# A change to a kernel

A Trainium2 kernel in Tile for eight cores. Each change is traced through the code before it is run; then its result is given, and at the end why.

## The inputs

From the reference program:

~~~python
D_MODEL = 1024
BATCH = 1
SEQ = 512
DEPTH = 2
CHUNK = 64
Q_BLOCK = 128
ROPE_THETA = 10000.0
EPS = 1e-6
NEG_INF = -1e30
A_HEADS = 8
A_KV_HEADS = 2
A_HEAD_DIM = 64
A_WINDOW = 128
A_WIN_CHUNKS = A_WINDOW // CHUNK
MLA_HEADS = 8
MLA_Q_RANK = 256
MLA_KV_RANK = 128
MLA_NOPE = 64
MLA_ROPE = 32
MLA_V = 64
FOX_HEADS = 8
FOX_HEAD_DIM = 64
N_BRANCH = 3
BRANCH_WIDTH = 512
P_HEADS = 8
P_NKEYS = 128
P_EXPERTS = P_NKEYS * P_NKEYS
P_DKEY = 128
P_HALF = P_DKEY // 2
P_TOPK = 16
P_TOKEN_BLOCK = 128
IN_SIZES = (A_HEADS * A_HEAD_DIM, A_KV_HEADS * A_HEAD_DIM, A_KV_HEADS * A_HEAD_DIM,
            MLA_Q_RANK, MLA_KV_RANK, MLA_ROPE,
            FOX_HEADS * FOX_HEAD_DIM, FOX_HEADS * FOX_HEAD_DIM, FOX_HEADS * FOX_HEAD_DIM, FOX_HEADS,
            N_BRANCH * D_MODEL)
IN_COLS = sum(IN_SIZES)
kernel_name = "hybrid_chunk_causal_swa_mla_fox_peer"
~~~

The reference program's inputs, by name, type and shape, before any split over the cores:

~~~text
x: bfloat16 [1, 512, 1024]
c: bfloat16 [1, 1024]
w_ada: bfloat16 [2, 1024, 6144]
b_ada: bfloat16 [2, 6144]
norm1_g: bfloat16 [2, 1024]
norm2_g: bfloat16 [2, 1024]
w_in: bfloat16 [2, 1024, 5800]
b_gate: bfloat16 [2, 3072]
b_forget: bfloat16 [2, 8]
swa_sink: bfloat16 [2, 8]
swa_qnorm: bfloat16 [2, 64]
swa_knorm: bfloat16 [2, 64]
mla_q_norm: bfloat16 [2, 256]
mla_w_q_up: bfloat16 [2, 256, 768]
mla_kv_norm: bfloat16 [2, 128]
mla_w_kv_up: bfloat16 [2, 128, 1024]
mla_qnorm: bfloat16 [2, 96]
mla_knorm: bfloat16 [2, 96]
fox_qnorm: bfloat16 [2, 64]
fox_knorm: bfloat16 [2, 64]
w_branch: bfloat16 [2, 3, 512, 1024]
w_out: bfloat16 [2, 1024, 1024]
peer_w_q: bfloat16 [2, 1024, 1024]
peer_sub_keys: bfloat16 [2, 2, 128, 64]
peer_u: bfloat16 [2, 16384, 1024]
peer_v: bfloat16 [2, 16384, 1024]
~~~

## The kernel

This version passes the check below. Parts that the changes do not touch are left out, as marked.

~~~python
import numpy as np
import ml_dtypes
import concourse.bass as bass
from concourse import mybir
A = mybir.AluOpType
AF = mybir.ActivationFunctionType
AX = mybir.AxisListType
BF = mybir.dt.bfloat16
F16 = mybir.dt.float16
F32 = mybir.dt.float32
U32 = mybir.dt.uint32
I32 = mybir.dt.int32
G8 = [list(range(8))]
CORES = ("core_a", "core_b", "hbm")
S = 512
H = 256
NEG = -1e30
EPS = 1e-6
def input_shard_spec():
    return {
        "x": (None, None, CORES),
        "norm1_g": (None, CORES),
        "norm2_g": (None, CORES),
        "b_forget": (None, CORES),
        "swa_sink": (None, CORES),
        "mla_w_q_up": (None, None, CORES),
        "mla_w_kv_up": (None, None, CORES),
        "w_branch": (None, None, None, CORES),
        "w_out": (None, None, CORES),
        "peer_u": (None, CORES, None),
        "peer_v": (None, CORES, None),
    }
def _consts():
    bf = ml_dtypes.bfloat16
    eye = np.eye(128, dtype=np.float32)
    p = np.arange(128)
    pos = np.arange(S, dtype=np.float32)
    def rope(dim):
        inv = (10000.0 ** (-np.arange(0, dim, 2, dtype=np.float32) / dim)).astype(np.float32)
        ang = pos[:, None] * inv[None, :]
        cs, sn = np.cos(ang).astype(np.float32), np.sin(ang).astype(np.float32)
        c = np.concatenate([cs, cs], 1)
        s = np.concatenate([-sn, sn], 1)
        t = np.stack([c, s], 0).reshape(2, 4, 128, dim)
        return np.ascontiguousarray(t.transpose(2, 0, 1, 3))
    causal = np.where(p[None, :] <= p[:, None], 0.0, NEG).astype(np.float32)
    chunk = np.where((p[None, :] // 64) <= (p[:, None] // 64), 0.0, NEG).astype(np.float32)
    j = np.arange(256)
    kc, qc = j[None, :] // 64, 2 + p[:, None] // 64
    swa = np.where((kc == qc) | (kc == qc - 1), 0.0, NEG).astype(np.float32)
    masks = np.concatenate([causal, chunk, swa], 1).astype(bf)
    f32 = np.concatenate([
        eye,
        (p[:, None] <= p[None, :]).astype(np.float32),
        np.ones((128, 128), np.float32),
    ], 1)
    f16 = np.concatenate([eye, np.broadcast_to(np.repeat(np.arange(128), 8)[None], (128, 1024)),
                          np.broadcast_to(np.repeat(np.arange(16), 32)[None], (128, 512))], 1).astype(np.float16)
    return dict(
        c_f32=np.ascontiguousarray(f32.astype(np.float32)),
        c_f16=np.ascontiguousarray(f16),
        c_bf=np.ascontiguousarray(np.concatenate([eye.astype(bf), np.ones((128, 128), bf), masks], 1)),
        c_ra=rope(64).reshape(128, -1),
        c_rb=rope(32).reshape(128, -1),
    )
def kernel(tc, ins, outs):
    nc = tc.nc
    out = outs[0]
    V, SC, PE, GP, SY = nc.vector, nc.scalar, nc.tensor, nc.gpsimd, nc.sync
    pid = nc.sync.partition_id()
    pid_a = nc.scalar.partition_id()
    hd = [nc.inline_tensor(v, name=k) for k, v in _consts().items()]
    w_in = ins["w_in"]
    from contextlib import ExitStack
    with ExitStack() as root:
        P0 = root.enter_context(tc.sbuf_pool(name="p0", bufs=1, reuse_waits="tile"))
        PS = root.enter_context(tc.psum_pool(name="ps", bufs=1))
        def pst(dt=F32, n=512, tag="m"):
            return PS.tile([128, n], dt, name="ps_" + tag, tag=tag, bufs={"m": 6, "u": 2}[tag])
        def T(name, shape, dt, bufs=1):
            return P0.tile(shape, dt, name=name, tag=name, bufs=bufs)
        RING = {"b8": (8192, 5), "b4": (4096, 6), "s2": (2312, 5), "s1": (1024, 7)}
        def R(tag, shape, dt):
            cap, bufs = RING[tag]
            raw = P0.tile([128, cap // 2], F16, name=tag, tag=tag, bufs=bufs)
            n = int(np.prod(shape[1:])) * (2 if dt in (F32, U32, I32) else 1)
            ap = raw[0:shape[0], 0:n]
            if dt != F16:
                ap = ap.bitcast(dt)
            if len(shape) == 2:
                return ap
            names = "abcd"[:len(shape) - 1]
            return ap.rearrange("p (" + " ".join(names) + ") -> p " + " ".join(names),
                                **{c: shape[1 + i] for i, c in enumerate(names[1:], 1)})
        def zs(z):
            return slice(z * H, (z + 1) * H)
        xin = R("s1", [128, 4, 128], BF)
        SY.dma_start(out=xin, in_=ins["x"][0].rearrange("(t p) d -> p t d", p=128))
        c32, c16, cbf = T("c32", [128, 384], F32), T("c16", [128, 1664], F16), T("cbf", [128, 768], BF)
        SC.dma_start(out=cbf[:], in_=hd[2][:, :])
        rows = T("rows", [30, 128], BF)
        SC.dma_start(out=rows[22:30, :], in_=ins["c"][0, :].rearrange("(k d) -> k d", k=8))
        SC.dma_start(out=rows[0:12, :], in_=ins["b_ada"].rearrange("l (m d) -> (l m) d", m=6)[:, bass.ds(pid_a * 128, 128)])
        SC.dma_start(out=c32[:], in_=hd[0][:, :])
        SC.dma_start(out=rows[12:14, :], in_=ins["norm1_g"][:, :])
        SC.dma_start(out=rows[14:16, :], in_=ins["norm2_g"][:, :])
        SC.dma_start(out=rows[16:22, :], in_=ins["b_gate"].rearrange("l (m d) -> (l m) d", m=3)[:, bass.ds(pid_a * 128, 128)])
        id32, tri, ones32 = c32[:, 0:128], c32[:, 128:256], c32[:, 256:384]
        id16 = c16[:, 0:128]
        iotaX = c16[:, 128:1152].rearrange("p (j t) -> p j t", t=8)
        iotaA = c16[:, 1152:1664].rearrange("p (a k) -> p a k", a=16)
        idbf, onesbf = cbf[:, 0:128], cbf[:, 128:256]
        m_causal, m_chunk, m_swa = cbf[:, 256:384], cbf[:, 384:512], cbf[:, 512:768]
        def coll_many(z, *items):
            with tc.collective(replica_groups=G8, shared_outs=[d for d, *_ in items], sems=len(items), stream=z) as cc:
                for i, (dst, src, pat, kind) in enumerate(items):
                    cc.remote_dma_broadcast_einops(dst, src, remote_sem=cc.sems[i], **{kind: pat})
                for i, (dst, *_) in enumerate(items):
                    cc.wait_inc(cc.sems[i], 16, acquire=[dst])
        def coll(z, dst, src, pat, kind="repeat"):
            coll_many(z, (dst, src, pat, kind))
        def rsqrt(ss, n, scale):
            w = T("nw", [128, 3, 64], F32, bufs=2)
            x, y, t = w[:, 0, 0:n], w[:, 1, 0:n], w[:, 2, 0:n]
            V.tensor_scalar(x, ss, scale, EPS, A.mult, A.add)
            V.tensor_scalar(t.bitcast(U32), x.bitcast(U32), 1, None, A.logical_shift_right)
            V.tensor_scalar(y.bitcast(I32), t.bitcast(I32), -1.0, 1597463007.0, A.mult, A.add)
            for _ in range(2):
                V.scalar_tensor_tensor(t, x, -0.5, y, A.mult, A.mult)
                V.tensor_tensor(t, t, y, A.mult)
                V.scalar_tensor_tensor(y, t, 1.5, y, A.add, A.mult)
            return y
        px = pst(BF, 1024)
        for t in range(4):
            PE.transpose(px[:, t * 128:(t + 1) * 128], xin[:, t, :], idbf)
        xT = T("xT", [128, S], F32)
        V.tensor_copy(xT[:], px[:, 0:512])
        anchors = {}
        def conditioning():
            pt = pst(BF, 1024)
            PE.transpose(pt[:, 0:30], rows[:, :], idbf[0:30, 0:30])
            rowT = T("rowT", [128, 30], F32)
            anchors["dve"] = V.tensor_copy(rowT[:], pt[:, 0:30]).ins.engine
            sg = T("sg", [128, 2, 8], F32)
            anchors["tanh"] = SC.activation(sg[:, 0], rowT[:, 22:30], AF.Tanh, scale=0.5).ins
            V.scalar_tensor_tensor(sg[:, 1], sg[:, 0], 1.0, rowT[:, 22:30], A.add, A.mult)
            V.tensor_scalar(sg[:, 1], sg[:, 1], 0.5, None, A.mult)
            V.tensor_scalar(rowT[:, 16:22], rowT[:, 16:22], 0.5, None, A.mult)
            chl = T("chl", [128, 8, 2], F16)
            V.tensor_copy(chl[:, :, 0], sg[:, 1])
            V.tensor_tensor(chl[:, :, 1], sg[:, 1], chl[:, :, 0], A.subtract)
            return rowT, chl
        def un_tile():
            return T("un", [128, 4, 1024], BF, bufs=2)
        acols = {}
        def ada_load(l, ms, after=None):
            if l == 0 and l not in acols:
                ws = [T("uT", [128, 8, 512], BF, bufs=4) for _ in range(2)]
                acols[l] = [ws[m // 2 and 1][:, :, (m - 2 * (m // 2 and 1)) * 128:(m - 2 * (m // 2 and 1) + 1) * 128] for m in range(6)]
            elif l not in acols:
                w = T("w16", [128, 8, 1024], BF)
                acols[l] = [w[:, :, m * 128:(m + 1) * 128] for m in range(6)]
            for m in ms:
                if after is not None:
                    GP.tensor_copy(acols[l][m][0:1, 0, 0:2], after)
                SY.dma_start(out=acols[l][m],
                             in_=ins["w_ada"][l].rearrange("(k p) c -> p k c", p=128)[:, :, bass.ds(pid * 128 + m * 1024, 128)])
        def ada(l, ms):
            m0, m1 = ms[0], ms[-1] + 1
            pm = pst()
            for m in ms:
                for k in range(8):
                    PE.matmul(pm[:, m * 2:m * 2 + 2], acols[l][m][:, k, :], chl[:, k, :], start=(k == 0), stop=(k == 7))
            if mods[l] is None:
                mods[l] = T(f"mod{l}", [128, 10], F32)
            md = mods[l]
            pm3 = pm[:, 0:12].rearrange("p (m c) -> p m c", c=2)
            V.tensor_reduce(md[:, m0:m1], pm3[:, m0:m1], axis=AX.X, op=A.add)
            V.tensor_tensor(md[:, m0:m1], md[:, m0:m1], rowT[:, l * 6 + m0:l * 6 + m1], A.add)
            for q, (sc, gr) in enumerate(((1, 12 + l), (4, 14 + l))):
                if sc in ms:
                    V.scalar_tensor_tensor(md[:, 6 + q:7 + q], md[:, sc:sc + 1], 1.0, rowT[:, gr:gr + 1], A.add, A.mult)
            if 2 in ms:
                V.tensor_scalar(md[:, 8:9], md[:, 2:3], 0.5, None, A.mult)
        def load_win(dst, l, c0, n):
            SY.dma_start(out=dst, in_=w_in[l].rearrange("(k p) c -> p k c", p=128)[:, :, bass.ds(c0, n)])
        W = {}
        def load_proj(l):
            wtl = T("w16", [128, 8, 1024], BF)
            wlat, wtok = wtl[:, :, 0:384], wtl[:, :, 384:801]
            SY.dma_start(out=wlat, in_=w_in[l].rearrange("(k p) c -> p k c", p=128)[:, :, 768:1152])
            load_win(wtok[:, :, 0:64], l, pid * 64, 64)
            load_win(wtok[:, :, 64:128], l, pid * 64 + 1184, 64)
            load_win(wtok[:, :, 128:192], l, (pid // 4) * 64 + 512, 64)
            load_win(wtok[:, :, 192:256], l, pid * 64 + 1696, 64)
            SY.dma_start(out=wtok[:, :, 256:288], in_=w_in[l].rearrange("(k p) c -> p k c", p=128)[:, :, 1152:1184])
            load_win(wtok[:, :, 288:289], l, pid + 2720, 1)
            load_win(wtok[:, :, 289:353], l, (pid // 4) * 64 + 640, 64)
            load_win(wtok[:, :, 353:417], l, pid * 64 + 2208, 64)
            wqup = T("wqup", [128, 2, 96], BF)
            SY.dma_start(out=wqup[:], in_=ins["mla_w_q_up"][l].rearrange("(k p) c -> p k c", p=128))
            wkvup = T("wkvup", [128, 128], BF)
            SY.dma_start(out=wkvup[:], in_=ins["mla_w_kv_up"][l])
            W.update(wlat=wlat, wtok=wtok, wqup=wqup, wkvup=wkvup)
        def load_gate(l, after=None):
            wgate = T("wgate", [128, 8, 384], BF)
            if after is not None:
                GP.tensor_copy(wgate[0:1, 0, 0:2], after)
            for i in range(3):
                load_win(wgate[:, :, i * 128:(i + 1) * 128], l, pid * 128 + 2728 + 1024 * i, 128)
            W.update(wgate=wgate)
        def load_mix(l, after=None):
            wb = T("wb", [64, 3, 8, 128], BF)
            if after is not None:
                GP.tensor_copy(wb[0:1, 0, 0, 0:2], after)
            for i in range(3):
                SY.dma_start(out=wb[:, i], in_=ins["w_branch"][l, i].rearrange("(r p) c -> p r c", p=64))
            wo = T("wo", [128, 8, 128], BF)
            SY.dma_start(out=wo[:], in_=ins["w_out"][l].rearrange("(k p) c -> p k c", p=128))
            W.update(wb=wb, wo=wo)
        def load_piece(dst, nme, l, b, after=None):
            if after is not None:
                GP.tensor_copy(dst[0:1, 0:4:2, 0:1].rearrange("p a b -> p (a b)"), after)
            for e in range(2):
                SY.dma_start(out=dst[:, 2 * e:2 * e + 2], in_=ins[nme][l].rearrange("(b e p) d -> b p e d", b=8, p=128)[2 * b + e])
        def last_on(engine):
            return next(i for i in reversed(nc.cur_bb.bb.instructions) if i.engine == engine)
        ssa_of = {}
        def sumsq(z):
            sq = R("s1", [128, H], F32)
            first = SC.activation(sq, xT[:, zs(z)], AF.Square)
            pss = pst()
            for t in range(2):
                PE.matmul(pss[:, t:t + 1], sq[:, t * 128:(t + 1) * 128], ones32[:, 0:1], start=True, stop=True)
            ssr = T("ssr", [128, 2], F32, bufs=2)
            V.tensor_copy(ssr[:], pss[:, 0:2])
            ssa = T("ssa", [128, 8, 2], F32, bufs=2)
            coll(("s", z), ssa[:], ssr[:], "R p f -> S p R f")
            ssa_of[z] = ssa
            return first
        def scaled(z, a):
            sst = T("sst", [128, 2], F32, bufs=2)
            V.tensor_reduce(sst[:], ssa_of[z][:].rearrange("p r f -> p f r"), axis=AX.X, op=A.add)
            r2 = rsqrt(sst[:], 2, 1.0 / 1024)
            anchors["rsqrt"] = last_on(anchors["dve"])
            r = pst()
            for t in range(2):
                PE.matmul(r[:, t * 128:(t + 1) * 128], r2[:, t:t + 1].broadcast_to([128, 128]), id32, start=True, stop=True)
            h = R("s1", [128, H], F32)
            V.scalar_tensor_tensor(h, xT[:, zs(z)], a, r[:, 0:H], A.mult, A.mult)
            return h
        hall, hown = {}, {}
        def norm1(l, z):
            md = mods[l]
            h = scaled(z, md[:, 6:7])
            hsl = R("s1", [128, 2, H], F16)
            V.tensor_scalar(hsl[:, 0], h, md[:, 0:1], None, A.add)
            V.scalar_tensor_tensor(hsl[:, 1], h, md[:, 0:1], hsl[:, 0], A.add, A.subtract)
            hown[z] = R("s1", [128, 8, 2, 32], F16)
            hall[z] = [R("b4", [128, 8, H], F16) for _ in range(2)]
            coll_many(("h", z), (hown[z], hsl.rearrange("p h (s t) -> p h s t", s=8), "R p h S t -> S p R h t", "rearrange"),
                      (hall[z][0], hsl[:, 0], "R p t -> S p R t", "repeat"),
                      (hall[z][1], hsl[:, 1], "R p t -> S p R t", "repeat"))
        def norm1_start():
            sq = R("s2", [128, S], F32)
            V.tensor_tensor(sq, xT[:], xT[:], A.mult)
            pss = pst()
            for t in range(4):
                PE.matmul(pss[:, t:t + 1], sq[:, t * 128:(t + 1) * 128], ones32[:, 0:1], start=True, stop=True)
            ssr = R("s1", [128, 4], F32)
            V.tensor_copy(ssr, pss[:, 0:4])
            ssa = R("s1", [128, 8, 4], F32)
            coll(("s", 0), ssa, ssr, "R p f -> S p R f")
            return ssa
        def norm1_first(ssa):
            md = mods[0]
            sst = R("s1", [128, 4], F32)
            V.tensor_reduce(sst, ssa.rearrange("p r f -> p f r"), axis=AX.X, op=A.add)
            r4 = rsqrt(sst, 4, 1.0 / 1024)
            r = pst()
            for t in range(4):
                PE.matmul(r[:, t * 128:(t + 1) * 128], r4[:, t:t + 1].broadcast_to([128, 128]), id32, start=True, stop=True)
            items = []
            for z in range(2):
                h = R("s1", [128, H], F32)
                V.scalar_tensor_tensor(h, xT[:, zs(z)], md[:, 6:7], r[:, zs(z)], A.mult, A.mult)
                hsl = R("s1", [128, 2, H], F16)
                V.tensor_scalar(hsl[:, 0], h, md[:, 0:1], None, A.add)
                V.scalar_tensor_tensor(hsl[:, 1], h, md[:, 0:1], hsl[:, 0], A.add, A.subtract)
                hown[z] = R("s1", [128, 8, 2, 32], F16)
                hall[z] = [R("b4", [128, 8, H], F16) for _ in range(2)]
                coll_many(("h", z), (hown[z], hsl.rearrange("p h (s t) -> p h s t", s=8), "R p h S t -> S p R h t", "rearrange"),
                          (hall[z][0], hsl[:, 0], "R p t -> S p R t", "repeat"),
                          (hall[z][1], hsl[:, 1], "R p t -> S p R t", "repeat"))
        h2, h2own = {}, {}
        def norm2(l, z):
            md = mods[l]
            h = scaled(z, md[:, 7:8])
            hs = R("s1", [128, H], F16)
            V.tensor_scalar(hs, h, md[:, 3:4], None, A.add)
            h2own[z] = R("s1", [128, 8, 32], F16)
            h2[z] = R("b4", [128, 8, H], F16)
            coll_many(("h", z), (h2own[z], hs.rearrange("p (s t) -> p s t", s=8), "R p S t -> S p R t", "rearrange"),
                      (h2[z], hs, "R p t -> S p R t", "repeat"))
        gt = T("gt", [128, 2, 194], F32)
        rowG = T("rowG", [128, 14], F32)
        def gain_cols():
            pt = pst(BF, 1024)
            PE.transpose(pt[:, 0:14], rows2[:, :], idbf[0:14, 0:14])
            return V.tensor_copy(rowG[:], pt[:, 0:14])
        keysT = []
        cols_of = []
        rows2 = T("rows2", [14, 128], BF)
        bases = {}
        def load_gains():
            growt = R("s1", [1, 2, 194], BF)
            for o, src in ((0, ins["swa_qnorm"][:, :]), (64, ins["swa_knorm"][:, :]),
                           (128, ins["mla_qnorm"][:, 64:96]), (160, ins["mla_knorm"][:, 64:96]),
                           (192, ins["swa_sink"][:, :]), (193, ins["b_forget"][:, :])):
                SC.dma_start(out=growt[0:1, :, o:o + src.shape[1]], in_=src.unsqueeze(0))
            V.memset(rows2[:], 0.0)
            for i, nme in enumerate(("fox_qnorm", "fox_knorm", "mla_qnorm", "mla_knorm")):
                SC.dma_start(out=rows2[2 * i:2 * i + 2, 0:64], in_=ins[nme][:, 0:64])
            SC.dma_start(out=rows2[8:12, :], in_=ins["mla_q_norm"].rearrange("l (c d) -> (l c) d", c=2))
            SC.dma_start(out=rows2[12:14, :], in_=ins["mla_kv_norm"][:, :])
            keysn = R("s1", [128, 2, 2, 64], BF)
            for l in range(2):
                SC.dma_start(out=keysn[:, l], in_=ins["peer_sub_keys"][l].rearrange("c k d -> k c d"))
            return growt, keysn
        def make_gains(growt):
            pg = pst()
            PE.matmul(pg[:, 0:388], onesbf[0:1, :], growt[0:1].rearrange("p l n -> p (l n)"), start=True, stop=True)
            SC.copy(gt[:].rearrange("p l n -> p (l n)"), pg[:, 0:388])
            V.tensor_scalar(gt[:, :, 64:128], gt[:, :, 64:128], 0.125, None, A.mult)
            for l in range(2):
                cl = T(f"cols{l}", [128, 2], F32)
                V.memset(cl[:, 0:1], 1.0)
                V.memset(cl[:, 1:2], 96.0 ** -0.5)
                V.scalar_tensor_tensor(cl[0:64, 0:1], rowG[0:64, l:l + 1], 0.125, rowG[0:64, 2 + l:3 + l], A.mult, A.mult)
                V.scalar_tensor_tensor(cl[0:64, 1:2], rowG[0:64, 4 + l:5 + l], 96.0 ** -0.5, rowG[0:64, 6 + l:7 + l], A.mult, A.mult)
                cols_of.append(cl)
        def make_keys(keysn):
            for l in range(2):
                kt_ = T(f"keysT{l}", [128, 128], BF)
                pk = pst(BF, 1024)
                PE.transpose(pk[:, 0:128], keysn[:, l].rearrange("p c d -> p (c d)"), idbf)
                V.tensor_copy(kt_[:], pk[:, 0:128])
                keysT.append(kt_)
        tabs = {}
        def load_base(eng):
            for nme, h_, d in (("ta", hd[3], 64), ("tb", hd[4], 32)):
                bases[nme] = R("s2", [128, 2, 4, d], F32)
                eng.dma_start(out=bases[nme].rearrange("p c t d -> p (c t d)"), in_=h_[:, :])
        def make_tables(l, eng):
            for nme, h_, d, g0 in (("ta", hd[3], 64, 0), ("tb", hd[4], 32, 128)):
                base = bases[nme]
                tb = T(nme, [128, 2, 4, 2, d], F32)
                e = d // 2
                for w in range(2):
                    g = gt[:, l, g0 + w * d:g0 + (w + 1) * d].unsqueeze(1).broadcast_to([128, 4, d])
                    eng.tensor_tensor(tb[:, 0, :, w], base[:, 0], g, A.mult)
                    eng.tensor_tensor(tb[:, 1, :, w, 0:e], base[:, 1, :, 0:e], g[:, :, e:d], A.mult)
                    eng.tensor_tensor(tb[:, 1, :, w, e:d], base[:, 1, :, e:d], g[:, :, 0:e], A.mult)
                tabs[nme] = tb
        vtok, kT = {}, {}
        lall, qkv, mq, nq, lf = {}, {}, {}, {}, {}
        lats = {}
        def latents_a(l, z):
            pl = pst()
            for c in range(3):
                for k in range(8):
                    PE.matmul(pl[:, c * 64:(c + 1) * 64], W["wlat"][:, k, c * 128:(c + 1) * 128],
                              hown[z][:, k].rearrange("p h t -> p (h t)"), start=(k == 0), stop=(k == 7))
            lat = T("lat", [128, 3, 32], F32)
            V.tensor_reduce(lat[:], pl[:, 0:192].rearrange("p (c h t) -> p c t h", c=3, h=2), axis=AX.X, op=A.add)
            lsq = T("lsq", [128, 3, 32], F32)
            lats[z] = lat, lsq
            SC.activation(lsq[:, 0:2], lat[:, 0:2], AF.Square, scale=1.0 / 16)
            SC.activation(lsq[:, 2], lat[:, 2], AF.Square, scale=128.0 ** -0.5)
        def latents_b(l, z):
            lat, lsq = lats[z]
            pls = pst()
            PE.matmul(pls[:, 0:32], ones32, lsq[:, 0], start=True, stop=False)
            PE.matmul(pls[:, 0:32], ones32, lsq[:, 1], start=False, stop=True)
            PE.matmul(pls[:, 32:64], ones32, lsq[:, 2], start=True, stop=True)
            y = rsqrt(pls[:, 0:64], 64, 1.0)
            for c in range(3):
                g = 8 + 2 * l + c if c < 2 else 12 + l
                V.scalar_tensor_tensor(lat[:, c], lat[:, c], rowG[:, g:g + 1], y[:, 32 * (c // 2):32 * (c // 2) + 32], A.mult, A.mult)
            lsend = T("lsend", [128, 2, 3, 32], F16)
            V.tensor_copy(lsend[:, 0], lat[:])
            V.tensor_tensor(lsend[:, 1], lat[:], lsend[:, 0], A.subtract)
            lall[z] = T("lall", [128, 6, 8, 32], F16)
            coll(("l", z), lall[z][:], lsend[:].rearrange("p h c t -> p (h c) t"), "R p f t -> S p f R t")
        pps_of = {}
        def project(l, z, hl):
            if hl == 0:
                qkv[z] = R("s2", [128, 2, 289], F32)
                pps_of[z] = [pst(), pst()]
            q, pps = qkv[z], pps_of[z]
            n = 289 if hl else 417
            for t in range(2):
                for k in range(8):
                    PE.matmul(pps[t][:, 0:n], hall[z][hl][:, k, t * 128:(t + 1) * 128], W["wtok"][:, k, 0:n],
                              start=(hl == 0 and k == 0), stop=(hl == 1 and k == 7))
                if hl:
                    SC.copy(q[:, t], pps[t][:, 0:289])
                    SC.copy(vtok[l][:, 0:3:2, 2 * z + t, :], pps[t][:, 289:417].rearrange("p (b d) -> p b d", b=2))
        def upproject(l, z):
            m_ = mq[z] = R("s2", [128, 2, 2, 96], F32)
            for t in range(2):
                pq = pst()
                n_ = 0
                for c in range(2):
                    for hl in range(2):
                        PE.matmul(pq[:, 0:96], lall[z][:, hl * 3 + c, 4 * t:4 * t + 4, :], W["wqup"][:, c, :], start=(n_ == 0), stop=(n_ == 3))
                        n_ += 1
                for hl in range(2):
                    PE.matmul(pq[:, 96:224], lall[z][:, hl * 3 + 2, 4 * t:4 * t + 4, :], W["wkvup"][:], start=(hl == 0), stop=(hl == 1))
                SC.copy(m_[:, t, 0, :], pq[:, 0:96])
                SC.copy(m_[:, t, 1, 0:64], pq[:, 96:160])
                SC.copy(vtok[l][:, 1, 2 * z + t], pq[:, 160:224])
        def forget(l, z):
            if z == 0:
                lf[l] = T("lf", [128, 2, 4], F32)
                V.memset(lf[l][:, 1, 0:1], 0.0)
            L = lf[l]
            f = T("fz", [128, 6, 2], F32)
            zz, m, x, y, e, n = (f[:, i] for i in range(6))
            V.tensor_scalar(zz, qkv[z][:, :, 288], gt[:, l, 193:194], None, A.add)
            V.scalar_tensor_tensor(m, zz, -1.0, zz, A.mult, A.min)
            SC.activation(y, m, AF.Exp)
            V.tensor_scalar(x, y, 1.0, None, A.add)
            V.tensor_scalar(y, y, 0.6931472, None, A.mult)
            SC.activation(e, y, AF.Exp)
            V.tensor_tensor(n, x, e, A.add)
            V.tensor_tensor(e, x, e, A.subtract)
            V.reciprocal(n, n)
            V.tensor_tensor(e, e, n, A.mult)
            V.scalar_tensor_tensor(y, e, 2.0, y, A.mult, A.add)
            SC.activation(e, y, AF.Exp, scale=-1.0)
            V.tensor_tensor(e, x, e, A.mult)
            V.scalar_tensor_tensor(y, e, -1.0, y, A.add, A.add)
            ts = slice(2 * z, 2 * z + 2)
            V.scalar_tensor_tensor(L[:, 0, ts], zz, 0.0, y, A.min, A.subtract)
            for t in range(2 * z, 2 * z + 2):
                if t:
                    V.tensor_tensor(L[:, 1, t:t + 1], L[:, 1, t - 1:t], L[:, 0, t - 1:t], A.add)
        def forget_sum(l, z):
            ts = slice(2 * z, 2 * z + 2)
            pf = pst()
            PE.matmul(pf[:, 0:2], tri, lf[l][:, 0, ts], start=True, stop=False)
            PE.matmul(pf[:, 0:2], ones32, lf[l][:, 1, ts], start=False, stop=True)
            V.tensor_scalar(nq[z][:, :, 257:258].rearrange("p t o -> p (t o)"), pf[:, 0:2], -1.0, None, A.mult)
        def head_norms(l, z):
            ts = slice(2 * z, 2 * z + 2)
            tq = qkv[z][:, :, 0:256].rearrange("p t (g d) -> p t g d", d=64)
            sqt = R("s2", [128, 2, 4, 64], F32)
            SC.activation(sqt, tq, AF.Square)
            rr = T("rr", [128, 8], F32, bufs=2)
            V.tensor_reduce(rr[:], sqt.rearrange("p t g d -> p (t g) d"), axis=AX.X, op=A.add)
            rr = rsqrt(rr[:], 8, 1.0 / 64).rearrange("p (t g) -> p t g", t=2)
            n_ = nq[z] = R("s2", [128, 2, 258], F32)
            o = n_.rearrange("p t (a b) -> p t a b", a=2)
            def bc(i):
                return rr[:, :, i:4:2].unsqueeze(3).broadcast_to([128, 2, 2, 64])
            V.tensor_tensor(o[:, :, :, 64:128], tq[:, :, 1:4:2], bc(1), A.mult)
            x = tq[:, :, 0:4:2]
            ta = tabs["ta"]
            t1, t2 = R("s1", [128, 2, 2, 64], F32), R("s1", [128, 2, 2, 64], F32)
            V.tensor_tensor(t1, x, ta[:, 0, ts], A.mult)
            V.tensor_tensor(t2[:, :, :, 0:32], x[:, :, :, 32:64], ta[:, 1, ts, :, 0:32], A.mult)
            V.tensor_tensor(t2[:, :, :, 32:64], x[:, :, :, 0:32], ta[:, 1, ts, :, 32:64], A.mult)
            V.tensor_tensor(t1, t1, t2, A.add)
            V.tensor_tensor(o[:, :, :, 0:64], t1, bc(0), A.mult)
            V.memset(n_[:, :, 128:129], 1.0)
        def mla_norms(l, z):
            ts = slice(2 * z, 2 * z + 2)
            m_ = mq[z]
# ... lines 480 to 482 left out
            SC.activation(ms, mg, AF.Square)
            mr = T("mr", [128, 4], F32, bufs=2)
            V.tensor_reduce(mr[:], ms, axis=AX.X, op=A.add)
            mr = rsqrt(mr[:], 4, 1.0 / 96)
            V.tensor_tensor(mg, mg, mr.unsqueeze(2).broadcast_to([128, 4, 96]), A.mult)
            x = m_[:, :, :, 64:96]
# ... lines 489 to 496 left out
        def head_transposes(l, z, b):
            D = dims[b]
# ... lines 499 to 504 left out
            if z == 0:
                kT[b] = T(f"kT{b}", [128, S], F32)
            q = qT[z, b] = T("qT", [128, H], F32, bufs=3)
            SC.copy(q[0:D, :], pz[0:D, 0:H])
            if b == 0:
# ... lines 510 to 514 left out
        def attention(l):
# ... lines 516 to 518 left out
            def stage_a(z, b, t):
                ps = pst()
                D = dims[b]
                T_ = 2 * z + t
# ... lines 523 to 530 left out
                else:
                    PE.matmul(ps[:, n - 128:n], idbf, m_chunk if b == 1 else m_causal, start=False, stop=True)
                st = T("st", [128, 3], F32, bufs=4)
                V.tensor_reduce(st[:, 0:1], ps[:, 0:nn], axis=AX.X, op=A.max, negate=True)
                pr = T("pr", [128, 516], F16, bufs=3)
                SC.activation(pr[:, 0:nn], ps[:, 0:nn], AF.Exp, bias=st[:, 0:1], accum_out=st[:, 1:2])
                V.reciprocal(st[:, 2:3], st[:, 1:2])
                V.tensor_scalar(pr[:, 0:n], pr[:, 0:n], st[:, 2:3], None, A.mult)
                live[z, b, t] = (pr, k0, n)
            def stage_c(z, b, t):
                pr, k0, n = live[z, b, t]
                ptp = pst(F16, 1024)
                for j in range(n // 128):
                    PE.transpose(ptp[:, j * 128:(j + 1) * 128], pr[:, j * 128:(j + 1) * 128], id16)
                pT = T("pT", [128, 512], F16, bufs=2)
                nc.any.tensor_copy(pT[:, 0:n], ptp[:, 0:n])
                live[z, b, t] = (pT, k0, n)
# ... lines 548 to 575 left out
        def gates(l, z, *which):
            for i in which:
                if i == 0:
                    gate[z] = T("gate", [128, 3, H], F16, bufs=2)
                pg = pst(tag="u")
                for k in range(8):
                    PE.matmul(pg[:, 0:H], W["wgate"][:, k, i * 128:(i + 1) * 128], hall[z][0][:, k, :], start=(k == 0), stop=(k == 7))
                SC.activation(gate[z][:, i], pg[:, 0:H], AF.Tanh, scale=0.5, bias=rowT[:, 16 + 3 * l + i:17 + 3 * l + i])
        yall = {}
        def branches(l, z):
# ... lines 586 to 596 left out
            coll(("y", z), yall[z], ys, "R p f -> S p R f")
            return last
        def mix_out(l, z):
            pm = pst()
            for r in range(8):
                last = PE.matmul(pm[:, 0:H], W["wo"][:, r, :], yall[z][:, r, :], start=(r == 0), stop=(r == 7))
            V.scalar_tensor_tensor(xT[:, zs(z)], pm[:, 0:H], mods[l][:, 8:9], xT[:, zs(z)], A.mult, A.add)
            return last
        ge, grecv = {}, {}
        rt = {}
        def route_scores(l, z):
            wq = W["wq"]
            pq = pst()
            for h in range(8):
                for k in range(8):
                    PE.matmul(pq[:, h * 32:(h + 1) * 32], wq[:, k, h * 128:(h + 1) * 128], h2own[z][:, k, :],
                              start=(k == 0), stop=(k == 7))
            qs = T("qs", [128, 8, 32], F16, bufs=1)
            SC.copy(qs[:].rearrange("p h t -> p (h t)"), pq[:, 0:256])
            sc = R("s2", [128, 2, 2, 128], F32)
# ... lines 617 to 691 left out
        def route_gates(l, z, q):
            kv, gsend = rt[z]
            t0 = q * 8
            if True:
                oj, oi = R("s2", [128, 128, 8], F16), R("s2", [128, 128, 8], F16)
                def bc(c):
                    return kv[:, c, t0:t0 + 8].unsqueeze(1).broadcast_to([128, 128, 8])
                V.tensor_tensor(oj, iotaX, bc(1), A.is_equal)
                V.tensor_tensor(oi, iotaX, bc(0), A.is_equal)
                GP.tensor_tensor(oi, oi, bc(2), A.mult)
                for y in range(2):
                    pg = pst()
# ... lines 704 to 711 left out
        def hidden(l, z, i2):
            if i2 == 0:
                ge[z] = R("b8", [128, 16, H], F16)
            pe = pst(tag="u")
            for ii in range(2):
                i = 2 * i2 + ii
                for k in range(8):
                    PE.matmul(pe[:, ii * H:(ii + 1) * H], uts[i // 4][:, k, (i % 4) * 128:(i % 4 + 1) * 128], h2[z][:, k, :],
                              start=(k == 0), stop=(k == 7))
            gelus.append(SC.activation(ge[z][:, 2 * i2:2 * i2 + 2].rearrange("p i t -> p (i t)"), pe[:], AF.Gelu).ins)
        prc = {}
        pvs = {}
        def weigh(z):
            g4 = ge[z].rearrange("p i (r t) -> p i r t", r=8)
            for i in range(0, 16, 2):
                V.tensor_tensor(g4[:, i:i + 2], g4[:, i:i + 2], grecv[z][:, :, i:i + 2, :].rearrange("p r i t -> p i r t"), A.mult)
# ... lines 728 to 741 left out
        def reduce_out(l, z):
            pr = pst()
            for r in range(8):
                PE.matmul(pr[:, 0:H], id16, prc[z][:, r], start=(r == 0), stop=(r == 7))
            V.scalar_tensor_tensor(xT[:, zs(z)], pr[:, 0:H], mods[l][:, 5:6], xT[:, zs(z)], A.mult, A.add)
        def store(z):
            po = pst()
            for t in range(2):
                PE.transpose(po[:, t * 128:(t + 1) * 128], xT[:, z * H + t * 128:z * H + (t + 1) * 128], id32)
            xo = R("s1", [128, H], BF)
            V.tensor_copy(xo, po[:, 0:H])
            xall = R("b4", [128, 8, H], BF)
            coll(("o", z), xall, xo, "R p f -> S p R f")
            for t in range(2):
                r0 = z * H + t * 128
                SY.dma_start(out=out[0, r0:r0 + 128, :].rearrange("p (r d) -> p r d", r=8), in_=xall[:, :, t * 128:(t + 1) * 128])
        pe_engine = [None]
        def do(fn, *args):
            prev = next((i for i in reversed(nc.cur_bb.bb.instructions) if i.engine == pe_engine[0]), None)
            with tc.issue_after(prev):
                return fn(*args)
        mods = [None, None]
        ssa4 = norm1_start()
# ... lines 765 to 772 left out
        do(norm1_first, ssa4)
        GP.tensor_copy(c16[0:1, 0:2], hown[1][0:1, 0, 0, 0:2])
        SY.dma_start(out=c16[:], in_=hd[1][:, :])
        dve = anchors["dve"]
        uns = []
        for l in range(2):
            vtok[l] = T("vtok", [128, 3, 4, 64], F16)
            uts = []
            def load_rest(after, n=4):
                for b in range(len(uns), n):
                    uns.append(un_tile()[:])
                    load_piece(uns[b], "peer_u", l, b, after if b < 2 + 2 * l else None)
            def u_transpose(i):
                b = i // 4
                if i % 4 == 0:
                    uts.append(T("uT", [128, 8, 512], BF, bufs=4))
                pu = pst(BF, 1024, "u")
                for k in range(8):
                    PE.transpose(pu[:, k * 128:(k + 1) * 128], uns[b][:, i % 4, k * 128:(k + 1) * 128], idbf)
                SC.copy(uts[b][:, :, (i % 4) * 128:(i % 4 + 1) * 128], pu[:].rearrange("p (k e) -> p k e", k=8))
            def us(i0, i1):
                for i in range(i0, i1):
                    do(u_transpose, i)
            def step(n):
                for _ in range(n):
                    do(next, at, None)
            nu = [0]
            def fill(n=1):
                us(nu[0], nu[0] + n)
                nu[0] += n
# ... lines 803 to 898 left out
            if l == 0:
                load_base(SY)
                make_tables(1, GP)
            W["wq"] = T("w16", [128, 8, 1024], BF)
            SY.dma_start(out=W["wq"][:], in_=ins["peer_w_q"][l].rearrange("(k p) c -> p k c", p=128))
# ... lines 904 to 925 left out
            do(norm2, l, 1)
            with tc.issue_after(anchors["rsqrt"]):
                route_pick(l, 0)
            for i2 in range(2, 4):
# ... lines 930 to 960 left out
            for b in range(2, 4):
                vt = T("uT", [128, 8, 512], BF, bufs=4)[:].rearrange("p k e -> p (k e)").rearrange("p (e d) -> p e d", e=4)
                load_piece(vt, "peer_v", l, b)
                vts.append(vt)
            uns = []
            if l == 0:
                for b in range(2):
                    uns.append(T("uT", [128, 8, 512], BF, bufs=4)[:].rearrange("p k e -> p (k e)").rearrange("p (e d) -> p e d", e=4))
                    load_piece(uns[b], "peer_u", 1, b)
            for d in range(8):
# ... lines 971 to 992 left out
~~~

## The check

Each version is built for the chip and then run in the instruction-level simulator with its race detector on. The run must end, and the outputs must be finite and agree with the reference within bounds. A version can fail by a data race, a semaphore race, a deadlock, NaN or inf, wrong values, a read of memory that it has not written, or a refusal by the build. The simulator fills memory that was never written with NaN and refuses most reads of bytes that still belong to an earlier tile. Tile gives a tile its slot at its first write; tiles of one tag take their slots in the order in which the code first writes them, while other ready work may be reordered; a deadlock over slots is found when the kernel is built.

## Change 1, to the kernel above

~~~diff
--- before.py
+++ after.py
@@ -130,6 +130,11 @@
                 V.tensor_tensor(t, t, y, A.mult)
                 V.scalar_tensor_tensor(y, t, 1.5, y, A.add, A.mult)
             return y
+        def rsqrt_pool(ss, n, scale):
+            y = T("nwp", [128, 4], F32, bufs=2)[:, 0:n]
+            GP.tensor_scalar(y, ss, scale, EPS, A.mult, A.add)
+            GP.tensor_scalar(y, y, -0.5, None, A.pow)
+            return y
         px = pst(BF, 1024)
         for t in range(4):
             PE.transpose(px[:, t * 128:(t + 1) * 128], xin[:, t, :], idbf)
@@ -241,8 +246,8 @@
         def scaled(z, a):
             sst = T("sst", [128, 2], F32, bufs=2)
             V.tensor_reduce(sst[:], ssa_of[z][:].rearrange("p r f -> p f r"), axis=AX.X, op=A.add)
-            r2 = rsqrt(sst[:], 2, 1.0 / 1024)
             anchors["rsqrt"] = last_on(anchors["dve"])
+            r2 = rsqrt_pool(sst[:], 2, 1.0 / 1024)
             r = pst()
             for t in range(2):
                 PE.matmul(r[:, t * 128:(t + 1) * 128], r2[:, t:t + 1].broadcast_to([128, 128]), id32, start=True, stop=True)
@@ -276,7 +281,7 @@
             md = mods[0]
             sst = R("s1", [128, 4], F32)
             V.tensor_reduce(sst, ssa.rearrange("p r f -> p f r"), axis=AX.X, op=A.add)
-            r4 = rsqrt(sst, 4, 1.0 / 1024)
+            r4 = rsqrt_pool(sst, 4, 1.0 / 1024)
             r = pst()
             for t in range(4):
                 PE.matmul(r[:, t * 128:(t + 1) * 128], r4[:, t:t + 1].broadcast_to([128, 128]), id32, start=True, stop=True)
~~~

### Trace

1. The diff, hunk by hunk.
   - Hunk 1 adds `rsqrt_pool`: a new tag "nwp", [128, 4] F32, bufs=2, and two `GP.tensor_scalar` instructions, the second with `A.pow`.
   - Hunk 2, in `scaled`: the anchor line moves ahead of the rsqrt, and `r2` comes from `rsqrt_pool(sst[:], 2, ...)`.
   - Hunk 3, in `norm1_first`: `r4 = rsqrt_pool(sst, 4, ...)`.

2. Shapes. `T("nwp", [128, 4], F32, bufs=2)[:, 0:n]` gives [128, 2] in `scaled` and [128, 4] in `norm1_first`. `sst[:]` is [128, 2]; the ring `sst` is [128, 4]. The matmul operand `r2[:, t:t + 1].broadcast_to([128, 128])` takes column t, below n in both. The old `y` was also a [128, n] F32 slice, so the consumer sees the same type.

3. Memory legality. GpSimd cannot touch PSUM. Is either operand there? `sst` is `T("sst", ...)` or `R("s1", ...)`, both from `P0`, an SBUF pool, and `y` is also from `P0`. The `latents_b` call, `rsqrt(pls[:, 0:64], ...)`, does read PSUM, but it keeps the Vector version.

4. Operation legality. Is `A.pow` accepted in a GpSimd tensor_scalar? The first instruction is mult then add with two immediates, an ordinary form. The second has one op, scalar2 None, as in `V.tensor_scalar(..., 0.5, None, A.mult)`. The Trainium skill does not say which ALU ops the Q7 tensor_scalar has; it only says the cores run software kernels with elementwise fp32 arithmetic. No printed line uses pow. This remains the open point for a refusal.

5. Values. x = sum/1024 + 1e-6, with sum a sum of squares, so x >= 1e-6 and x**-0.5 is finite and at most 1000. The old code approximated this with two Newton steps from the bit-trick seed; a direct power is at least as close unless the op is crude. Could the base be negative or unwritten? `V.tensor_reduce(sst...)` writes all n columns before the read, and `ssa` holds all 8 ranks after `cc.wait_inc(..., acquire=[dst])`. No NaN source appears.

6. In-place and Pool ordering. The second instruction reads `y`, which the first wrote, on one engine. The Q7 cores are not synchronised between instructions, but core k reads only its own partitions 16k..16k+15 here. Tile tracks the RAW dependency as well. Start partition is 0 in both, so no cross-core read arises.

7. Slots. "nwp" has 2 slots of 16 bytes, padded by the allocator, so growth is small. The third allocation must wait for the matmuls reading the first; those two matmuls need only `id32` and `r`, and nothing they need comes after the third write. No cycle from this tag. "nw" loses uses; its remaining writers and readers are all on Vector, each finishing inside its rsqrt apart from the returned y. The "sst" slots, 2, are now released after a Pool read.

8. The anchor. `anchors["rsqrt"] = last_on(anchors["dve"])` now runs straight after `V.tensor_reduce(sst...)`. Does `last_on` find a Vector instruction there? `anchors["dve"]` is set by `conditioning()`, which supplies `rowT` to `ada`, and `scaled` is reached from `norm1` and `norm2` later. The most recent Vector instruction is that reduce. It is used in `with tc.issue_after(anchors["rsqrt"]): route_pick(l, 0)`, after `do(norm2, l, 1)`. The anchor adds a NoSync edge on Vector, so route_pick's Vector work queues behind the reduce.

9. Can route_pick now sit ahead of `h` on Vector, and can that cycle? The old anchor already preceded `V.scalar_tensor_tensor(h, ...)`, so h was never held before route_pick. The only change is that the seven or so rsqrt instructions left the Vector queue. route_pick's body is left out; nothing printed makes its Vector work wait for h2 of z=1.

10. Pool queue blocking. Pool is FIFO. Earlier Pool work includes `GP.tensor_copy(wgate..., after)`, table building and `GP.tensor_tensor(oi, ...)`. Could rsqrt_pool stand behind a Pool instruction that waits for its own result? `GP.tensor_copy(c16[0:1, 0:2], hown[1]...)` needs the norm1_first collective, but is written after it, so rsqrt_pool comes first. In `scaled`, the `after` copies depend on values written earlier in code. A cycle would need reordering against data dependence, and Tile schedules only ready work. `do`'s edge covers the PE engine alone. Closed by dependence order.

11. Races. The producer on Vector, two Pool ops and the PE reader are all tile accesses, so Tile emits the semaphores Vector to Pool and Pool to PE. The collectives gain no new increment.

12. Weighing. Nothing printed produces a race, deadlock, NaN or wrong value. The riskiest new access is the PE read of `r2`, now from Pool, closed by Tile's tracking of the `nwp` tile. The residual risk is a refusal of pow on this engine, with no line or page against it. Forecast: it passes.

Verdict before the run: it passes the check (chance of passing: 77 in 100).

### Result

The version was refused by the build.

~~~text
AssertionError: tensor_scalar on nc.gpsimd: op0=pow and op1=bypass must each be one of bypass, add, subtract, mult, max, min, is_equal, is_gt, is_ge, is_le, is_lt, the Pool engine's TENSOR_SCALAR op set (neuron-cc: NCC_IXCG966 "Instruction engine check failed (Pool)"; a bit-vector op pair is a Vector-engine-only form there, NCC_IBIR766). not_equal and the bit-vector ops run on nc.vector.tensor_scalar; divide, pow, mod and abs_max on neither engine's tensor_scalar
~~~

## Trying a fix

The refused instruction is the second one of `rsqrt_pool`, `GP.tensor_scalar(y, y, -0.5, None, A.pow)`: op0 is pow, and op1 is bypass because the call gives no second op. Step 4 left this form open; pow is outside the Pool set listed, and the message denies it to Vector's tensor_scalar too. Change 1 brought the line in, and both `scaled` and `norm1_first` reach it; no other printed line uses pow. The repair tried here forms x**-0.5 from mult and add. The integer seed of `rsqrt` shifts right, a bit-vector op also refused here, but multiplying the int32 view by -0.5 before adding 1597463007.0 replaces the shift. Two Newton steps follow as Pool mult and add. Taking the three columns from tag "nw" adds no space.

~~~diff
--- before.py
+++ after.py
@@ -132,7 +132,13 @@
             return y
         def rsqrt_pool(ss, n, scale):
-            y = T("nwp", [128, 4], F32, bufs=2)[:, 0:n]
-            GP.tensor_scalar(y, ss, scale, EPS, A.mult, A.add)
-            GP.tensor_scalar(y, y, -0.5, None, A.pow)
+            w = T("nw", [128, 3, 64], F32, bufs=2)
+            x, y, t = w[:, 0, 0:n], w[:, 1, 0:n], w[:, 2, 0:n]
+            GP.tensor_scalar(x, ss, scale, EPS, A.mult, A.add)
+            GP.tensor_scalar(y.bitcast(I32), x.bitcast(I32), -0.5, 1597463007.0, A.mult, A.add)
+            for _ in range(2):
+                GP.tensor_tensor(t, x, y, A.mult)
+                GP.tensor_tensor(t, t, y, A.mult)
+                GP.tensor_scalar(t, t, -0.5, 1.5, A.mult, A.add)
+                GP.tensor_tensor(y, y, t, A.mult)
             return y
         px = pst(BF, 1024)
~~~

Every Pool op is now mult or add, both in the listed set. The seed differs from the old one only by fp32 rounding of the integer, so two Newton steps should reach the old accuracy. Tag "nw" keeps its 2 slots and its order of first writes, and "nwp" disappears. The new risk is the int32 view in a Pool tensor_scalar, which no printed line uses; a fault hidden in left-out lines is less likely. Chance of passing: 84 in 100.

The patched version passed the check.

The run confirms that the refusal is gone and that `rsqrt_pool` meets the bounds; the patched version was not run on a chip. The patch cures the fault for the check and keeps the root on Pool. It gives up the short two-instruction form: ten Pool instructions replace two. Sharing "nw" was not tested alone. "only by fp32 rounding of the integer" is not exact: the old shift also dropped the lowest bit.

## Why change 1 failed

The build holds each Pool `tensor_scalar` to a fixed op set, as its message states, and the unused second op is allowed, so the power alone decides. Before the change these callers took the root on Vector from a shift, an integer seed and two Newton rounds, with no power op, and no printed line issued a `tensor_scalar` on Pool.

On a chip. The build refuses this version, so no program exists and nothing reaches a chip.

The trace in hindsight. Step 12 went wrong. Step 4 asked the right question, "Is `A.pow` accepted in a GpSimd tensor_scalar?", called it the open point, and step 12 then set it aside with "no line or page against it". That treats the absence of a rule as permission. The printed code held a warning: the passing kernel builds its inverse root without a power op, and in its printed lines the Pool compute instructions are `tensor_copy`, one `GP.tensor_tensor` with mult and, through `eng`, more mults. The new op on a new engine had no printed precedent. That is a reason for a lower chance, though not a proof of refusal: the patched version's int32 view in a Pool `tensor_scalar` had no precedent either, and it passed. The exact op set appears in the message, not in the printed code.

Step 9 is also loose: "seven or so rsqrt instructions" left Vector. Counting gives 3 set-up lines plus 2 rounds of 3, which is 9. Step 7 speaks of two matmuls reading a slot; that is the count in `scaled`, while `norm1_first` issues four.

To carry over. When a change moves arithmetic to the Pool engine with an ALU op that no passing line uses there, check that op against the engine's allowed set for that very instruction form; if it is not known to be in the set, look for the same value built from ops that are, as mult and add gave the inverse root here.
